# A change to a kernel

A Trainium2 kernel in raw Bass. Each change is traced through the code before it is run; then its result is given, and at the end why.

## The inputs

From the reference program:

~~~python
D_MODEL = 1024
BATCH = 1
SEQ = 128
DEPTH = 2
DEC_BATCH = 1
DEC_SEQ = 1024
PAST_LEN = 128
GRID_W = 64
N_MIXERS = 2
N_HYENA = (DEPTH + 1) // 2
N_SSD = DEPTH // 2
RMS_EPS = 1e-6
HY_SHORT_W = 3
HY_EMB = 33
HY_BANDS = (HY_EMB - 1) // 2
HY_HIDDEN = 64
HY_SHORT_DECAY_FRAC = 0.3
HY_LONG_DECAY_FRAC = 1.5
HY_DECAY_TARGET = 1e-2
HY_MAX_DECAY = math.log(HY_DECAY_TARGET) / HY_SHORT_DECAY_FRAC
HY_MIN_DECAY = math.log(HY_DECAY_TARGET) / HY_LONG_DECAY_FRAC
SSD_D_INNER = 2 * D_MODEL
SSD_HEAD_DIM = 64
SSD_HEADS = SSD_D_INNER // SSD_HEAD_DIM
SSD_GROUPS = 4
SSD_STATE = 128
SSD_CONV_W = 5
SSD_CHUNK = 128
SSD_XBC = SSD_D_INNER + 2 * SSD_GROUPS * SSD_STATE
SSD_IN = SSD_D_INNER + SSD_XBC + 2 * SSD_HEADS
N_EXPERTS = 16
EXPERT_FF = 1024
EC_FACTOR = 2
kernel_name = 'hybrid_hyena_ssd_expert_choice_dit_step'
~~~

The reference program's inputs, by name, type and shape:

~~~text
x_prompt: float32 [1, 128, 1024]
x_sample: float32 [1, 1024, 1024]
state_ssd: float32 [1, 1, 2, 32, 64, 128]
c: float32 [1, 1024]
c_ctx: float32 [1024]
norm_g: float32 [2, 2, 1024]
ada_w: float32 [2, 1024, 6144]
ada_b: float32 [2, 6144]
hy_in_w: float32 [1, 1024, 3072]
hy_in_b: float32 [1, 3072]
hy_short_w: float32 [1, 3, 3072]
hy_short_b: float32 [1, 3072]
hy_f_w1: float32 [1, 33, 64]
hy_f_b1: float32 [1, 64]
hy_f_w2: float32 [1, 64, 64]
hy_f_b2: float32 [1, 64]
hy_f_w3: float32 [1, 64, 2048]
hy_f_freq: float32 [1, 64]
hy_f_bias: float32 [1, 1024]
hy_out_w: float32 [1, 1024, 1024]
ssd_in_w: float32 [1, 1024, 5184]
ssd_conv_w: float32 [1, 5, 3072]
ssd_conv_b: float32 [1, 3072]
ssd_dt_bias: float32 [1, 2, 32]
ssd_A_log: float32 [1, 2, 32]
ssd_D: float32 [1, 32]
ssd_norm_g: float32 [1, 2048]
ssd_out_w: float32 [1, 2048, 1024]
moe_router: float32 [2, 1024, 16]
moe_w_gate: float32 [2, 16, 1024, 1024]
moe_w_up: float32 [2, 16, 1024, 1024]
moe_w_down: float32 [2, 16, 1024, 1024]
final_norm_g: float32 [1024]
~~~

## The kernel

This version passes the check below. Parts that the changes do not touch are left out, as marked.

~~~python
from contextlib import ExitStack
import numpy as np
import concourse.bass as bass
from concourse import mybir
F32 = mybir.dt.float32
F32R = mybir.dt.float32r
U32 = mybir.dt.uint32
ALU = mybir.AluOpType
ACT = mybir.ActivationFunctionType
AX = mybir.AxisListType
P = 128
D = 1024
KD = D // P
TILES = 9
CTX_ROWS = 128
LAT = 1024
# ... lines 17 to 22 stand in the diff
NFFT = 2 * LAT
HEADS = 32
HEAD = 64
INNER = 2 * D
GROUPS = 4
XBC_TILES = 24
Z_TILES = 16
EXPERTS = 16
CAP_LAT = 2 * LAT // EXPERTS
CAP_CTX = 2 * CTX_ROWS // EXPERTS
SLOTS = CAP_LAT + CAP_CTX
# ... lines 34 to 47 left out
    def __init__(self, eng, sem, base=0):
        self.eng, self.sem, self.base, self.n = eng, sem, base, 0
# ... lines 50 to 55 left out
class Mem:
    def __init__(self, nc, ctx, prefix=""):
        self.nc, self.ctx, self.prefix, self.sems = nc, ctx, prefix, []
        ctx.callback(self.clear)
    def clear(self):
        self.nc.clear_and_free_semaphores(self.sems)
        self.nc.all_engine_barrier()
    def sb(self, name, shape, dt=F32):
        return self.ctx.enter_context(self.nc.sbuf_tensor(self.prefix + name, shape, dt))
    def psum(self, name="banks"):
        return self.ctx.enter_context(self.nc.psum_tensor(self.prefix + name, [P, 8, HALF], F32))
    def sem(self, name):
        sem = self.nc.alloc_semaphore(name=self.prefix + name)
        self.sems.append(sem)
        return sem
ADA_SLOTS = 4
ADA_K = KD // ADA_SLOTS
# ... lines 73 to 75 left out
class Modulation:
    def __init__(self, io, keep, ring, rows, s_in, s_acc):
        self.keep, self.ring, self.rows, self.s_in, self.s_acc = keep, ring, rows, s_in, s_acc
        self.ada = io["ada_w"].rearrange("l (u k p) n -> p l u k n", p=P, u=ADA_SLOTS)
    def load_ahead(self, sp, n):
        at, half = n * HALF, ADA_SLOTS // 2
        for v in range(2):
            us = slice(v * half, (v + 1) * half)
            sp.dma_start(self.ahead[:, n - 1, us, :, :], self.ada[:, 0, us, :, at:at + HALF]).then_inc(self.s_ahead[n - 1][v], 16)
    def load(self, sp, n):
        layer, at = n // 12, n % 12 * HALF
        for u in range(ADA_SLOTS):
            if n:
                sp.wait_ge(self.s_acc, (ADA_SLOTS * (n - 1) if n > FRONT_PIECES else 0) + u + 1)
            sp.dma_start(self.ring[:, u, :, :], self.ada[:, layer, u, :, at:at + HALF]).then_inc(self.s_in[u], 16)
    def product(self, pe, n, out):
        ahead = 1 <= n < FRONT_PIECES
        ring = self.ahead[:, n - 1, :, :, :] if ahead else self.ring
# ... lines 94 to 108 left out
def phase_front(nc, io, keep):
    mod = keep["modulation"]
    rows = mod.rows
    with ExitStack() as ctx:
        m = Mem(nc, ctx, "front_")
        RING = 3
# ... lines 115 to 125 left out
        xr, pos, xn, junk = work[:, 0:RING, :], work[:, 3:5, :], work[:, 5:7, :], work[:, 7, :]
        hf = m.sb("h", [P, HF, KD, P])
        st = m.sb("stats", [P, 2, 3])
        pb = keep["first_banks"]
# ... lines 130 to 141 left out
        s_gain = m.sem("gain_ready")
        s_x = [m.sem(f"x_in{b}") for b in range(RING)]
        s_pos = [m.sem(f"pos_in{b}") for b in range(2)]
        s_add = m.sem("x_added")
        s_sq = m.sem("squared")
        s_rt = m.sem("root")
        s_rc = m.sem("reciprocal")
        s_xn = m.sem("scaled")
        s_xt = m.sem("x_transposed")
# ... lines 151 to 170 left out
        with nc.Block() as block:
            @block.sync
            def _(sp):
                sp.dma_start(cond_rows[0:8, :], io["c_ctx"].rearrange("(k p) -> k p", p=P)).then_inc(s_c, 16)
                sp.dma_start(cond_rows[8:16, :], io["c"][0].rearrange("(k p) -> k p", p=P)).then_inc(s_c, 16)
                filt.load(sp)
                mod.load(sp, 0)
                for n in range(1, FRONT_PIECES):
                    mod.load_ahead(sp, n)
                for t in range(TILES):
                    b = t % RING
                    if t >= RING:
                        sp.wait_ge(s_xn, t - RING + 1)
                    sp.dma_start(xr[:, b, :], src(t)).then_inc(s_x[b], 16)
                    if t:
                        if t >= 3:
                            sp.wait_ge(s_add, t - 2)
                        sp.dma_start(pos[:, t % 2, :], io["pos"][(t - 1) * P:t * P, :]).then_inc(s_pos[t % 2], 16)
                    if t in WEIGHTS_BEHIND:
                        hyena_weights(sp, io, keep, t - WEIGHTS_BEHIND[0])
                hyena_weights(sp, io, keep, 2)
                mod.load(sp, FRONT_PIECES)
            @block.gpsimd
            def _(pool):
                for n, name in enumerate(("hy_f_b1", "hy_f_b2", "hy_f_freq")):
                    for half in range(2):
                        pool.dma_start(stage[F_ROW + n:F_ROW + n + 1, 3, half * HY_HID:(half + 1) * HY_HID], io[name]
                                       ).then_inc(s_stage, 16)
                for n, (source, at, cnt) in enumerate(keep["param_rows"]):
                    pool.dma_start(stage[at[1]:at[1] + cnt, at[0], :], source).then_inc(s_stage, 16)
                pool.dma_start(d_all[:, :], io["ssd_D"].partition_broadcast(P)).then_inc(s_d, 16)
            @block.scalar
            def _(act):
# ... lines 204 to 216 left out
                def tile_evict(t):
# ... lines 218 to 222 left out
                    for k in range(0, ACT_K):
                        gain, shift = args(t, k)
# ... lines 225 to 295 left out
            def _(dve):
# ... lines 297 to 318 left out
                def tile_evict(t):
# ... lines 320 to 322 left out
                    for k in range(ACT_K, KD):
                        gain, shift = args(t, k)
# ... lines 325 to 372 left out
def phase_norm(nc, io, keep, layer):
    x_rows = io["x_dram"].rearrange("(t p) d -> t p d", p=P)
    with ExitStack() as ctx:
        m = Mem(nc, ctx, f"norm{layer}_")
        RING = 4
        xr = m.sb("x", [P, RING, D])
        xn = m.sb("xn", [P, 2, D])
        junk = m.sb("junk", [P, D])
# ... lines 381 to 388 left out
        st = m.sb("stats", [P, 2, 3])
        pb = keep["ssd_banks"]
        s_x = [m.sem(f"x_in{b}") for b in range(RING)]
        s_warm = m.sem("root_table_in")
        s_sq = m.sem("squared")
        s_rt = m.sem("root")
        s_rc = m.sem("reciprocal")
# ... lines 396 to 407 left out
            def _(sp):
                for t in range(TILES):
                    b = t % RING
                    if t >= RING:
                        sp.wait_ge(s_xn, t - RING + 1)
                    sp.dma_start(xr[:, b, :], x_rows[t]).then_inc(s_x[b], 16)
                    if t == LOADS_BEHIND:
                        ssd_first(sp, io, keep)
# ... lines 416 to 536 left out
        pb = keep["first_banks"]
        s_hi, s_lo = keep["s_hy_lead"], keep["s_hy_rest"]
        s_mm = m.sem("projected")
        s_zero = m.sem("pads_zero")
# ... lines 541 to 552 left out
        s_gain = m.sem("gain_columns_ready")
# ... lines 554 to 742 left out
            def _(pool):
                for blk in range(LAST_BLOCK):
                    pool.wait_ge(s_cv, 3 * blk + 3)
                    store_x0(pool, blk, s_x0[blk % 2])
                    pool.wait_ge(s_ur, 3 * (blk + 1))
                    store_u(pool, blk, s_us[blk % 2])
                for b in range(2):
                    pool.wait_ge(s_x0[b], 64 - 16 * b)
                    pool.wait_ge(s_us[b], 64 - 16 * b)
# ... lines 752 to 758 left out
class Filter:
    PIECES = 3
    WIDTH = FOLD // PIECES
    def __init__(self, nc, m, io, filt, prm, columns, later, mod):
        self.io, self.filt, self.col = io, filt, columns
        self.bias, self.freq = [prm[:, 3, F_ROW + n:F_ROW + n + 1] for n in range(2)], prm[:, 3, F_ROW + 2:F_ROW + 3]
        with ExitStack() as until_lead:
            self.z, arg, turns = [until_lead.enter_context(nc.sbuf_tensor("filter_" + name, shape, F32)) for name, shape in
                                  (("clock", [HY_EMB, TAPS]), ("angle", [P, FOLD]), ("turns", [P, FOLD]))]
            mod.ahead = until_lead.enter_context(nc.sbuf_tensor("pieces_ahead", [P, FRONT_PIECES - 1, ADA_SLOTS, ADA_K, HALF], F32))
# ... lines 769 to 780 left out
        io, s_in = self.io, self.s_in
        eng.dma_start(self.z[:, :], io["zfeat"]).then_inc(s_in, 16)
        eng.dma_start(self.w1[:, :], io["hy_f_w1"][0]).then_inc(s_in, 16)
        for half in range(2):
# ... lines 785 to 848 left out
    at = slice(h * HALF, (h + 1) * HALF)
# ... lines 850 to 859 left out
def phase_long_conv(nc, io, keep):
    with ExitStack() as ctx:
        m = Mem(nc, ctx, "conv_")
        with ExitStack() as rounded:
            rates, win_r, ut_r, taps_r, z_r, kf_ctx_r = [
                rounded.enter_context(nc.sbuf_tensor("conv_rounded_" + name, shape, F32R)) for name, shape in CONV_TILES]
# ... lines 866 to 883 left out
        pb = m.psum()
# ... lines 885 to 905 left out
        s_g = m.sem("g_ready")
# ... lines 907 to 1236 left out
            def _(pool):
                for h in range(2):
                    if h:
                        pool.wait_ge(s_iv, h * CT_HALF)
                    for a, b in zip(FWD_PIECES, FWD_PIECES[1:]):
                        pool.dma_start(rates[:, a:b], io["fwd"][:, a:b]).then_inc(s_fwd, 16)
class Router:
    COLS = 32
    BATCHES = ((0, 5), (5, TILES))
    def __init__(self, m, io, keep, layer, pb, turn_bank, part_bank, small_bank):
        self.io, self.keep, self.layer = io, keep, layer
# ... lines 1248 to 1258 left out
        self.st = m.sb("stats", [P, 2, 3])
# ... lines 1260 to 1262 left out
        self.junk = m.sb("junk", [P, D])
        self.s_wr = m.sem("router_in")
        self.s_pad = m.sem("router_padded")
        self.s_add = m.sem("adder_ready")
        self.s_vec = m.sem("vectors_in")
        self.s_sq = m.sem("squared")
        self.s_rt = m.sem("root")
# ... lines 1270 to 1284 left out
        io, layer = self.io, self.layer
# ... lines 1286 to 1364 left out
    def rows(self, dve, ch, t, x):
        b, c = t % 2, CTX if t == 0 else LATENT
        st, hr, vec = self.st, self.hr, self.vec
# ... lines 1368 to 1396 left out
def phase_hyena_out(nc, io, keep):
    x_rows = io["x_dram"].rearrange("(t p) d -> t p d", p=P)
    with ExitStack() as ctx:
        m = Mem(nc, ctx, "hyout_")
        G_RING = 3
# ... lines 1402 to 1409 left out
        pb = m.psum()
# ... lines 1411 to 1413 left out
        s_g = [m.sem(f"g_in{b}") for b in range(G_RING)]
# ... lines 1415 to 1418 left out
        s_x = [m.sem(f"x_in{b}") for b in range(3)]
# ... lines 1420 to 1431 left out
        with nc.Block() as block:
# ... lines 1433 to 1464 left out
            def _(act):
# ... lines 1466 to 1471 left out
                for half in range(2):
                    act.wait_ge(s_w[half], 16)
                    for piece in range(W_PIECES):
                        ks, cols = weight_piece(half, piece)
# ... lines 1476 to 1493 left out
            def _(pool):
                for t in range(TILES):
                    pool.wait_ge(s_sum, t + 1)
                    pool.dma_start(x_rows[t], xr[:, t % 3, :]).then_inc(s_st[t % 3], 16)
                    router.store(pool, t)
                for b in range(3):
                    pool.wait_ge(s_st[b], 48)
                router.stored(pool)
# ... lines 1502 to 1533 left out
            def _(dve):
                ch = Chain(dve, router.s_dve)
                def rest_of_weights(half):
                    for piece in range(W_PIECES):
                        ks, cols = weight_piece(half, piece)
# ... lines 1539 to 1588 left out
    name, half = (("moe_w_gate", 0), ("moe_w_up", 0), ("moe_w_gate", 1), ("moe_w_up", 1),
                  ("moe_w_down", 0), ("moe_w_down", 1))[j]
    return io[name][layer].rearrange("e (k p) n -> p e k n", p=P)[:, expert, :, half * HALF:(half + 1) * HALF]
class Choice:
    def __init__(self, m, keep, pb):
        SEG = 64 + EXPERTS
        self.keep, self.pb = keep, pb
# ... lines 1596 to 1605 left out
        pb, keep, vals, idxf, four = self.pb, self.keep, self.vals, self.idxf, self.four
# ... lines 1607 to 1613 left out
    def choose(self, dve, ch):
# ... lines 1615 to 1617 left out
        for r in range(CAP_LAT // 8):
            now, then = cur[:, r % 2, :], cur[:, 1 - r % 2, :]
            eight = slice(8 * r, 8 * r + 8)
# ... lines 1621 to 1625 left out
        ch.step(dve.tensor_scalar(late[:, 1, :], idxf[32:32 + EXPERTS, ::-1], float(HALF), None, ALU.add))
        ch.step(dve.tensor_copy(ctx_top[:, 0, :], vals[64:SEG, 0:CAP_CTX]))
        ch.link(dve.tensor_copy(ctx_top[:, 1, :], idxf[64:SEG, 0:CAP_CTX]))
        first = slice(0, EXPERTS)
# ... lines 1630 to 1634 left out
        for n in range(2):
            ch.step(dve.tensor_copy(four[:, n, :, 0:CAP_CTX],
                                    ctx_top[:, n, :].unsqueeze(1).broadcast_to([EXPERTS, 4, CAP_CTX])))
        ch.link(dve.tensor_tensor(idxf[first, :], idxf[first, :], late[:, 1, :], ALU.add))
        dve.memset(early[0:1, 0:1], 0.0).then_inc(self.s_top, 1)
    def tables(self, dve):
        keep, pb = self.keep, self.pb
        dve.memset(keep["idx_lat"][:, EXPERTS:], 0)
        dve.memset(keep["idx_ctx"][:, EXPERTS:], 0)
# ... lines 1644 to 1649 stand in the diff
            dve.tensor_scalar(keep["idx_quarter"][:, j, :], pb[0:CAP_CTX, 0, 48:48 + EXPERTS], 4.0, float(j),
                              ALU.mult, ALU.add)
def phase_choose(nc, io, keep, layer):
    with ExitStack() as ctx:
        m = Mem(nc, ctx, f"choose{layer}_")
        pb = m.psum()
        choice = Choice(m, keep, pb)
        s_dve = m.sem("dve")
        with nc.Block() as block:
            @block.sync
            def _(sp):
                for j in range(PIECES):
                    sp.dma_start(keep["ring"][:, j, :, :], expert_piece(io, layer, j, 0)).then_inc(keep["s_ring"][j], 16)
            @block.tensor
            def _(pe):
                choice.turn(pe)
            @block.vector
            def _(dve):
                ch = Chain(dve, s_dve)
                choice.choose(dve, ch)
                choice.tables(dve)
def phase_route(nc, io, keep, layer):
    x_rows = io["x_dram"].rearrange("(t p) d -> t p d", p=P)
    h_rows = io["h_dram"].rearrange("(t p) d -> t p d", p=P)
    with ExitStack() as ctx:
        m = Mem(nc, ctx, f"route{layer}_")
        H_RING = 3
        COLS = 32
        BATCHES = ((0, 5), (5, TILES))
        xr = m.sb("x", [P, TILES, D])
        hr = m.sb("h", [P, H_RING, D])
        junk = m.sb("junk", [P, D])
# ... lines 1682 to 1686 left out
        st = m.sb("stats", [P, 3, TILES])
# ... lines 1688 to 1692 left out
        pb = m.psum()
# ... lines 1694 to 1698 left out
        s_x = [m.sem(f"x_in{t}") for t in range(TILES)]
        s_sq = m.sem("squared")
        s_rt = m.sem("root")
        s_dve = m.sem("dve")
        s_add = m.sem("adder_ready")
# ... lines 1704 to 1716 left out
        with nc.Block() as block:
# ... lines 1718 to 1741 left out
            def _(pool):
                for t in range(TILES):
                    pool.wait_ge(s_h, t + 1)
                    pool.dma_start(h_rows[t], hr[:, t % H_RING, :]).then_inc(s_hs[t % H_RING], 16)
            @block.scalar
            def _(act):
                def stats(t):
# ... lines 1749 to 1783 left out
            def _(pe):
# ... lines 1785 to 1816 left out
                for t in range(TILES + 2):
# ... lines 1818 to 1823 left out
                    if t == 2:
                        pe.wait_ge(s_add, 1)
# ... lines 1826 to 1832 left out
            def _(dve):
# ... lines 1834 to 1836 left out
                dve.tensor_reduce(adder[:, :], keep["ident"].rearrange("p (j f) -> p f j", f=COLS)[:, 0:EXPERTS, :], AX.X, ALU.add
                                  ).then_inc(s_add, 1)
# ... lines 1839 to 1859 left out
                def soft(n):
                    a, b = BATCHES[n]
                    dve.wait_ge(s_ex, n + 1)
                    ch.link(dve.tensor_reduce(top[:, 1, a:b], ex[:, a:b, :], AX.X, ALU.add))
                    ch.link(dve.reciprocal(top[:, 2, a:b], top[:, 1, a:b]))
                    dve.tensor_tensor(aff[:, a:b, :], ex[:, a:b, :], top[:, 2, a:b].unsqueeze(2).broadcast_to([P, b - a, EXPERTS]),
                                      ALU.mult).then_inc(s_af, 1)
                def keep_affinities(group):
                    dve.wait_ge(s_at, group + 1)
                    row, width = ((64, P), (0, HALF), (32, HALF))[group]
                    dve.tensor_copy(cur[row:row + EXPERTS, 0, 0:width], pb[0:EXPERTS, TURN_BANK, 0:width]).then_inc(s_ct, 1)
                rows(0)
                for t in range(TILES + 2):
# ... lines 1873 to 1876 left out
                    if t == BATCHES[0][1] + 1:
# ... lines 1878 to 1884 left out
                keep_affinities(2)
                dve.wait_ge(s_ct, 3)
# ... lines 1887 to 1897 stand in the diff
        hid_parts = m.sb("hid_parts", [P, 2, KD, CAP_LAT], F32R)
        hid_ctx = m.sb("hid_ctx", [P, KD, 32])
        wd = m.sb("down_parts", [P, 2, 2, KD, HALF], F32R)
        yr = m.sb("yr", [P, D])
        yc = m.sb("yc", [P, QUARTER])
        g2 = m.sb("g2", [P, D])
        g2c = m.sb("g2_ctx", [P, QUARTER])
        pb = m.psum()
        ring = keep["ring"]
        s_ring = keep["s_ring"]
        s_g2 = m.sem("gates_in")
        s_xe = m.sem("rows_gathered")
        s_tx = m.sem("rows_transposed")
        s_xt = m.sem("xt_ready")
        s_gu = m.sem("gate_up_done")
# ... lines 1913 to 1918 left out
        s_dn = m.sem("down_done")
        s_yr = m.sem("y_rows_ready")
        s_sc = m.sem("scattered")
# ... lines 1922 to 1927 stand in the diff
                sp.dma_start(g2[:, :], io["vec_dram"][layer, LATENT, V_G2:V_G2 + 1, :].partition_broadcast(P)).then_inc(s_g2, 16)
                for j in range(4):
                    sp.dma_start(g2c[32 * j:32 * j + 32, :],
                                 io["vec_dram"][layer, CTX, V_G2:V_G2 + 1, j * QUARTER:(j + 1) * QUARTER].partition_broadcast(32)
                                 ).then_inc(s_g2, 16)
                with sp.Fori(1, EXPERTS) as e:
                    for j in range(PIECES):
                        if j < 4:
                            sp.wait_ge(s_gu, e * 8 - (4 if j < 2 else 0))
# ... lines 1937 to 1942 stand in the diff
                    return bass.IndirectOffsetOnAxis(ap=keep[table][rows, e:e + 1], axis=0)
                def gather(e):
                    pool.indirect_dma_start(xe[:, :], None, io["h_dram"], at("idx_lat", e)).then_inc(s_xe, 16)
                    pool.indirect_dma_start(xc[:, :], None, io["h_dram"], at("idx_ctx", e, slice(0, CAP_CTX))).then_inc(s_xe, 16)
                gather(0)
                for e in range(EXPERTS):
                    if e:
                        pool.wait_ge(s_sc, e * 80)
# ... lines 1951 to 1967 stand in the diff
                    for k in range(KD):
                        pe.transpose(pb[:, 4 + k // 4, (k % 4) * P:(k % 4 + 1) * P], xe[:, k * P:(k + 1) * P], ident[:, :])
                    for k in range(KD):
# ... lines 1971 to 1979 stand in the diff
                        if f % 4 == 0:
                            pe.wait_ge(s_ring[2 * half], e * 16 + 16)
# ... lines 1982 to 1984 left out
                        for j in range(2):
                            for k in range(KD):
# ... lines 1987 to 1995 stand in the diff
                    for k in range(KD):
                        for j in range(4):
                            ins = pe.matmul(pb[32 * j:32 * j + 32, CTX_BANK, 0:QUARTER], hid_ctx[:, k, :],
                                            ring[:, 4 + j // 2, k, j % 2 * QUARTER:(j % 2 + 1) * QUARTER],
# ... lines 2000 to 2006 stand in the diff
                            for a, b in ((0, 0), (0, 1), (1, 0)):
# ... lines 2008 to 2013 stand in the diff
                    act.wait_ge(s_tx, e1)
                    act.activation(xt[:, 0:4, 0:CAP_LAT], pb[:, 4, :].rearrange("p (a c) -> p a c", c=P), ACT.Copy
                                   ).then_inc(s_xt, 1)
                    act.activation(xt[:, 4:8, 0:CAP_LAT], pb[:, 5, :].rearrange("p (a c) -> p a c", c=P), ACT.Copy
                                   ).then_inc(s_xt, 1)
                    act.activation(xt[:, :, CAP_LAT:SLOTS], pb[:, 6, 0:P].rearrange("p (a c) -> p a c", c=CAP_CTX), ACT.Copy
                                   ).then_inc(s_xt, 1)
                def lead(e, half, part):
                    if part == 0:
                        act.wait_ge(s_ring[4 + half], e * 16 + 16)
                    ks = slice(4 * part, 4 * part + 4)
                    act.activation(wd[:, half, 0, ks, :], ring[:, 4 + half, ks, :], ACT.Copy).then_inc(s_wh, 1)
# ... lines 2026 to 2034 stand in the diff
                        elif f >= 2:
                            act.wait_ge(s_hid, e * 16 + 2 * (f - 1))
                        act.activation(sg[:, f % 2, :], pb[:, 2 * (f % 2), 0:SLOTS], ACT.Silu).then_inc(s_sg, 1)
# ... lines 2038 to 2044 stand in the diff
                    dve.wait_ge(s_wh, e * 4 + (2 * half + part + 1))
# ... lines 2046 to 2055 stand in the diff
                        dve.tensor_tensor(hid[:, f % 2, :], up[:, 0:CAP_LAT], sg[:, f % 2, 0:CAP_LAT], ALU.mult
                                          ).then_inc(s_hid, 1)
                        dve.tensor_tensor(hid_ctx[:, f, 0:CAP_CTX], up[:, CAP_LAT:SLOTS], sg[:, f % 2, CAP_LAT:SLOTS], ALU.mult
                                          ).then_inc(s_hid, 1)
                        dve.wait_ge(s_hh, e * 8 + (f + 1))
                        dve.tensor_tensor(hid_parts[:, 1, f, :], hid[:, f % 2, :], hid_parts[:, 0, f, :].bitcast(F32),
                                          ALU.subtract).then_inc(s_hl, 1)
                        if f >= 4:
# ... lines 2064 to 2076 stand in the diff
        keep["ring"] = m.sb("ring", [P, PIECES, KD, HALF])
        keep["s_ring"] = [m.sem(f"weights_in{j}") for j in range(PIECES)]
# ... lines 2079 to 2084 stand in the diff
            phase_route(nc, io, keep, layer)
        else:
            phase_choose(nc, io, keep, layer)
        phase_experts(nc, io, keep, layer)
R_DT, R_DA, R_CUM, R_W, R_TOT = range(5)
# ... lines 2090 to 2117 left out
    at = z_tile_of(q) * P if x is None else INNER + x * P
# ... lines 2119 to 2141 left out
def phase_ssd_in(nc, io, keep):
    with ExitStack() as ctx:
# ... lines 2144 to 2156 left out
        pb = keep["ssd_banks"]
# ... lines 2158 to 2164 left out
        s_zero = m.sem("pads_zero")
# ... lines 2166 to 2181 left out
        s_out = m.sem("ctx_stored")
# ... lines 2183 to 2219 left out
        with nc.Block() as block:
            @block.sync
            def _(sp):
# ... lines 2223 to 2233 left out
                def keep_rows(g):
                    for part in range(3):
                        wait_taken(sp, unit(g, U_X[3] + part))
                    sp.dma_start(io["xrow_dram"][:, :, g * GW:(g + 1) * GW].rearrange("t p c -> p t c"), xrow).then_inc(s_xs, 16)
# ... lines 2238 to 2444 left out
                def keep_rows(n):
                    u, (t0, t1) = U_ROWS + n, ROW_PARTS[n]
                    act.wait_ge(s_unit, u + 1)
                    act.activation(S(2)[:, t0 * P:t1 * P], side(u)[0:2 * HEADS, 0:(t1 - t0) * P], ACT.Copy).then_inc(s_side[u % 2], 1)
# ... lines 2449 to 2655 left out
            def _(pool):
                for q in range(TILES_IN):
                    x, s_done = xbc_tile_of(q), s_st[q % 2]
                    if x is None:
                        pool.wait_ge(s_ev, q + 1)
                        pool.dma_start(io["z_dram"][:, :, z_tile_of(q), :].rearrange("t p c -> p t c"),
                                       out[:, q % 2, 0:TOK].rearrange("p (t c) -> p t c", c=P)).then_inc(s_done, 16)
                    else:
                        pool.wait_ge(s_si, XBC_BEFORE[q] + 1)
                        group, at = (x // 4, x % 4) if x < Z_TILES else (x % 4, 4 + (x - Z_TILES) // 4)
                        pool.dma_start(io["xbc_dram"][0, :, group, at, :], out[:, q % 2, 0:P]).then_inc(s_done, 16)
                        pool.dma_start(io["xbc_dram"][1:, :, group, at, :].rearrange("t p c -> p t c"),
                                       out[:, q % 2, LAT_AT:].rearrange("p (t c) -> p t c", c=P)).then_inc(s_done, 16)
                    if q == LEAD_IN:
                        for n in range(3):
                            wait_taken(pool, U_ROWS + n)
                        pool.dma_start(io["row_dram"].rearrange("t r l -> r t l"),
                                       S(2).rearrange("p (t l) -> p t l", l=P)).then_inc(s_cr, 16)
                for b in range(2):
                    pool.wait_ge(s_st[b], STORED_BEFORE[TILES_IN + b])
                pool.wait_ge(s_cr, 16)
def phase_scan(nc, io, keep):
    x_rows = io["x_dram"].rearrange("(t p) d -> t p d", p=P)
    N = TILES * GROUPS
    RING = 3
    with ExitStack() as ctx:
# ... lines 2682 to 2691 left out
        yc = m.sb("yc", [P, RING, 4, P])
# ... lines 2693 to 2699 left out
        st = m.sb("stats", [P, 2])
        pb = m.psum()
# ... lines 2702 to 2705 left out
        s_x = [m.sem(f"x_in{b}") for b in range(2)]
# ... lines 2707 to 2713 left out
        s_fx = m.sem("forward_exponents")
# ... lines 2715 to 2718 left out
        s_y = m.sem("y_done")
        s_yk = m.sem("y_kept")
        s_zg = m.sem("gated")
        s_sq = m.sem("squared")
        s_pj = m.sem("projected")
        s_add = m.sem("partial_sums")
        s_red = m.sem("squares_summed")
        s_ss = m.sem("norm_summed")
        s_rt = m.sem("root")
        s_rcp = m.sem("inverse_root")
# ... lines 2729 to 2739 left out
        with nc.Block() as block:
# ... lines 2741 to 2832 left out
            def _(act):
# ... lines 2834 to 2838 left out
                def decays(n):
# ... lines 2840 to 2843 left out
                    for h in range(GH):
                        col = g * GH + h
                        ins = act.activation(cum[:, r, FWD, h, :], cum[:, r, FWD, h, :], ACT.Relu,
                                             bias=rates[:, t, R_CUM, col:col + 1], scale=-1.0)
# ... lines 2848 to 2852 left out
                def square(n):
                    t, g = n // GROUPS, n % GROUPS
                    act.wait_ge(s_zg, n + 1)
                    if t:
                        act.wait_ge(s_red, t)
                    act.activation(sq[:, g, :], yc[:, n % RING, :, :].rearrange("p a l -> p (a l)"), ACT.Square).then_inc(s_sq, 1)
                def root(t):
# ... lines 2860 to 2874 left out
            def _(dve):
# ... lines 2876 to 2900 left out
                def gating(n):
                    t, g, r = n // GROUPS, n % GROUPS, n % RING
                    dve.wait_ge(s_y, n + 1)
                    if n >= RING:
                        dve.wait_ge(s_pj, n - RING + 1)
                        dve.wait_ge(s_sq, n - RING + 1)
# ... lines 2907 to 2911 left out
                    dve.tensor_tensor(yc[:, r, :, :], yc[:, r, :, :], zg[:, r, :, :], ALU.mult).then_inc(s_zg, 1)
# ... lines 2913 to 2923 left out
                def residual(t):
                    dve.wait_ge(s_rt, t + 1)
                    dve.reciprocal(st[:, 1:2], st[:, 0:1]).then_inc(s_rcp, 1)
                    dve.wait_ge(s_rcp, t + 1)
# ... lines 2928 to 2935 left out
                    dve.wait_ge(s_x[t % 2], 16 * (t // 2 + 1))
                    dve.wait_ge(s_pe, t + 1)
                    dve.tensor_tensor(xr[:, t % 2, :], xr[:, t % 2, :], tmp[:, :], ALU.add).then_inc(s_sum, 1)
                def sum_squares(t):
                    dve.wait_ge(s_sq, 4 * t + 4)
                    dve.tensor_tensor(part[:, :, :], sq[:, 0:2, :], sq[:, 2:4, :], ALU.add).then_inc(s_add, 1)
                    dve.wait_ge(s_add, 3 * t + 1)
                    dve.tensor_tensor(part[:, 0, :], part[:, 0, :], part[:, 1, :], ALU.add).then_inc(s_add, 1)
                    dve.wait_ge(s_add, 3 * t + 2)
                    dve.tensor_tensor(part[:, 1, 0:2 * P], part[:, 0, 0:2 * P], part[:, 0, 2 * P:4 * P], ALU.add).then_inc(s_add, 1)
                    dve.wait_ge(s_add, 3 * t + 3)
# ... lines 2947 to 2950 left out
                for n in range(N + 4):
# ... lines 2952 to 2959 left out
                        scale_w(n)
                    if n >= 5 and n % 4 == 1:
# ... lines 2962 to 3011 stand in the diff
        tri = m.sb("tri", [P, 5, P])
        keep = {
            "tri": tri, "ident": tri[:, 0, :],
            "eps": m.sb("eps", [P, 1]),
            "cur": m.sb("affinities", [64 + EXPERTS, 2, HALF]),
# ... lines 3017 to 3021 left out
            "s_const": ctx.enter_context(nc.semaphore("const_in")),
# ... lines 3023 to 3033 left out
        with nc.Block() as block:
            @block.sync
            def _(sp):
                sp.dma_start(tri[:, :, :], io["tri"].rearrange("p (a b) -> p a b", b=P)).then_inc(keep["s_const"], 16)
        hyena = ctx.enter_context(ExitStack())
        early = Mem(nc, hyena, "hyena_")
        with nc.sbuf_tensor("hyena_rounded_work", [P, KD * D], F32R) as rounded:
# ... lines 3041 to 3049 left out
        ring = early.sb("ring", [P, ADA_SLOTS, ADA_K, HALF])
# ... lines 3051 to 3076 left out
        with ExitStack() as ssd:
            keep["rates"] = ssd.enter_context(nc.sbuf_tensor("rates", [P, TILES, 5, 2 * HEADS], F32))
            with ExitStack() as inner:
                keep["h_parts"] = [inner.enter_context(nc.sbuf_tensor(f"h1_{part}", [P, KD, TOK], F32R))
                                   for part in ("leading", "trailing")]
                early = Mem(nc, inner, "ssd_")
# ... lines 3083 to 3090 left out
                keep["s_ssd_dt_split"] = early.sem("dt_weights_split")
                keep["ssd_banks"] = early.psum()
                phase_norm(nc, io, keep, 1)
# ... lines 3094 to 3100 stand in the diff
    q = D // 4
    omega = (1.0 / (10000.0 ** (np.arange(q, dtype=np.float32) / np.float32(q)))).astype(np.float32)
# ... lines 3103 to 3107 left out
        at = np.concatenate([np.arange(n), n - np.arange(n)])
        at[n] = 0
# ... lines 3110 to 3161 left out
    io = {n[3:]: nc.dram_tensor(n, a.shape, F32, kind="ExternalInput").ap() for n, a in arrays.items()}
# ... lines 3163 to 3169 left out
    arrays, io = lay_out(nc, inputs)
# ... lines 3171 to 3173 left out
~~~

## The check

Each version is built for the chip and then run in the instruction-level simulator with its race detector on. The run must end, and the outputs must be finite and agree with the reference within bounds. A version can fail by a data race, a semaphore race, a deadlock, NaN or inf, wrong values, a read of memory that it has not written, or a refusal by the build. The simulator fills memory that was never written with NaN and refuses most reads of bytes that still belong to an earlier tile.

## Change 1, to the kernel above

~~~diff
--- before.py
+++ after.py
@@ -17,6 +17,7 @@
 TOK = CTX_ROWS + LAT
 CTX, LATENT = 0, 1
 EPS = 1e-6
+DEPTH = 2
 HALF = 512
 HY_HID = 64
 HY_EMB = 33
@@ -1644,6 +1645,7 @@
         dve.wait_ge(self.s_it, 1)
         dve.tensor_copy(keep["gate_lat"][:, :], pb[:, 0, 0:EXPERTS])
         dve.tensor_scalar(keep["idx_lat"][:, 0:EXPERTS], pb[:, 0, 16:16 + EXPERTS], float(CTX_ROWS), None, ALU.add)
+        dve.tensor_copy(keep["idx_last"][:, :], pb[:, 0, 16 + LAST_EXPERT:16 + EXPERTS])
         dve.tensor_copy(keep["gate_ctx"][:, :], pb[:, 0, 32:32 + EXPERTS])
         dve.tensor_copy(keep["idx_ctx"][:, 0:EXPERTS], pb[0:CAP_CTX, 0, 48:48 + EXPERTS])
         for j in range(4):
@@ -1887,11 +1889,14 @@
                 choice.choose(dve, ch)
                 choice.tables(dve)
 QUARTER = D // 4
+LAST_EXPERT = EXPERTS - 1
+CTX_LOAD_AT = 6
 def phase_experts(nc, io, keep, layer):
     with ExitStack() as ctx:
         m = Mem(nc, ctx, f"moe{layer}_")
         xe = m.sb("xe", [P, D])
-        xc = m.sb("xc", [CAP_CTX, D])
+        xc_all = m.sb("xc", [P, D])
+        xc = xc_all[0:CAP_CTX, :]
         xt = m.sb("xt", [P, KD, SLOTS])
         sg = m.sb("sg", [P, 2, SLOTS])
         hid = m.sb("hid", [P, 2, CAP_LAT])
@@ -1922,6 +1927,32 @@
         s_zero = m.sem("ctx_padding_zero")
         ident = keep["ident"]
         LAT_BANK, CTX_BANK = (5, 4), 7
+        final = layer == DEPTH - 1
+        LATE = LAST_EXPERT
+        if final:
+            x_rows = io["x_dram"].rearrange("(t p) d -> t p d", p=P)
+            freed = ring[:, :, :, :].rearrange("p j k n -> p (j k n)").rearrange("p (r d) -> p r d", d=D)
+            fx = [freed[:, 8, :]] + [freed[:, t, :] for t in range(TILES - 1)]
+            gain, junk = freed[:, 9, :], xc_all
+            fst = m.sb("final_stats", [P, 3, TILES + 2])
+            rst = m.sb("last_stats", [P, 5])
+            s_fx = [m.sem(f"x_in{t}") for t in range(TILES)]
+            s_gain = m.sem("final_gain_in")
+            s_fsq = m.sem("squared")
+            s_frt = m.sem("root")
+            s_frc = m.sem("reciprocal")
+            s_fy = m.sem("y_ready")
+            s_fy0 = m.sem("ctx_y_ready")
+            s_out = m.sem("y_stored")
+            s_xl = m.sem("last_rows_gathered")
+            s_add = m.sem("last_rows_added")
+            s_lsq = m.sem("last_rows_squared")
+            s_leps = m.sem("first_half_of_squares")
+            s_lrt = m.sem("last_rows_root")
+            s_lrc = m.sem("last_rows_reciprocal")
+            s_ly = m.sem("last_rows_ready")
+            s_ls = m.sem("last_rows_stored")
+            BATCHES = ((1, 6), (6, TILES))
         with nc.Block() as block:
             @block.sync
             def _(sp):
@@ -1937,6 +1968,22 @@
                         else:
                             sp.wait_ge(s_dn, e * 3 - 1)
                         sp.dma_start(ring[:, j, :, :], expert_piece(io, layer, j, e)).then_inc(s_ring[j], 16)
+                if final:
+                    sp.wait_ge(s_sc, LATE * 80)
+                    sp.wait_ge(s_gu, LATE * 8 + 4)
+                    for t in range(1, TILES):
+                        sp.dma_start(fx[t], x_rows[t]).then_inc(s_fx[t], 16)
+                    sp.wait_ge(s_gu, LATE * 8 + 8)
+                    sp.dma_start(gain, io["final_norm_g"].rearrange("(a d) -> a d", a=1).partition_broadcast(P)).then_inc(s_gain, 16)
+                    for t in range(1, TILES):
+                        if t == CTX_LOAD_AT:
+                            sp.wait_ge(s_sc, LATE * 80 + 64)
+                            sp.dma_start(fx[0], x_rows[0]).then_inc(s_fx[0], 16)
+                        sp.wait_ge(s_fy, t)
+                        sp.dma_start(io["y_sample"][0, (t - 1) * P:t * P, :], fx[t]).then_inc(s_out, 16)
+                    sp.wait_ge(s_fy0, 1)
+                    sp.dma_start(io["y_prompt"][0], fx[0]).then_inc(s_out, 16)
+                    sp.wait_ge(s_out, 16 * TILES)
             @block.gpsimd
             def _(pool):
                 def at(table, e, rows=slice(0, P)):
@@ -1951,17 +1998,32 @@
                         pool.wait_ge(s_xe, (e + 1) * 32)
                         pool.drain()
                     pool.wait_ge(s_tx, e + 1)
-                    gather(e + 1)
+                    if e < LATE:
+                        gather(e + 1)
+                    elif final:
+                        pool.indirect_dma_start(xe[:, :], None, io["x_dram"], at("idx_lat", e)).then_inc(s_xl, 16)
+                        for t in range(1, TILES):
+                            pool.wait_ge(s_fx[t], 16)
+                        pool.wait_ge(s_xl, 16)
                     pool.wait_ge(s_yr, e * 3 + 1)
                     for j in range(4):
                         pool.indirect_dma_start(io["x_dram"].rearrange("t (a c) -> (t a) c", a=4),
                                                 bass.IndirectOffsetOnAxis(ap=keep["idx_quarter"][:, j, e:e + 1], axis=0),
                                                 yc[32 * j:32 * j + CAP_CTX, :], None, compute_op=ALU.add).then_inc(s_sc, 16)
-                    pool.wait_ge(s_yr, e * 3 + 3)
-                    pool.indirect_dma_start(io["x_dram"], at("idx_lat", e), yr[:, :], None, compute_op=ALU.add
-                                            ).then_inc(s_sc, 16)
-                pool.wait_ge(s_sc, EXPERTS * 80)
-                pool.wait_ge(s_xe, (EXPERTS + 1) * 32)
+                    if final and e == LATE:
+                        pool.wait_ge(s_ly, 1)
+                        pool.wait_ge(s_out, 16 * (TILES - 1))
+                        pool.indirect_dma_start(io["y_sample"][0], bass.IndirectOffsetOnAxis(ap=keep["idx_last"][:, 0:1], axis=0),
+                                                xe[:, :], None).then_inc(s_ls, 16)
+                        pool.wait_ge(s_sc, e * 80 + 64)
+                        pool.wait_ge(s_ls, 16)
+                    else:
+                        pool.wait_ge(s_yr, e * 3 + 3)
+                        pool.indirect_dma_start(io["x_dram"], at("idx_lat", e), yr[:, :], None, compute_op=ALU.add
+                                                ).then_inc(s_sc, 16)
+                if not final:
+                    pool.wait_ge(s_sc, EXPERTS * 80)
+                pool.wait_ge(s_xe, EXPERTS * 32)
             @block.tensor
             def _(pe):
                 def turn_rows():
@@ -1971,9 +2033,7 @@
                         ins = pe.transpose(pb[:, 6, k * CAP_CTX:(k + 1) * CAP_CTX], xc[:, k * P:(k + 1) * P],
                                            ident[0:CAP_CTX, 0:CAP_CTX])
                     ins.then_inc(s_tx, 1)
-                pe.wait_ge(s_xe, 32)
-                turn_rows()
-                with pe.Fori(0, EXPERTS) as e:
+                def expert(e, last):
                     pe.wait_ge(s_xt, e * 3 + 3)
                     for f in range(KD):
                         half, col = f // 4, (f % 4) * P
@@ -1987,9 +2047,11 @@
                                 ins = pe.matmul(pb[:, 2 * (f % 2) + j, 0:SLOTS], ring[:, 2 * half + j, k, col:col + P],
                                                 xt[:, k, :], start=(k == 0), stop=(k == KD - 1))
                         ins.then_inc(s_gu, 1)
-                    pe.wait_ge(s_xe, e * 32 + 64)
+                    if not last:
+                        pe.wait_ge(s_xe, e * 32 + 64)
                     pe.wait_ge(s_yr, e * 3)
-                    turn_rows()
+                    if not last:
+                        turn_rows()
                     pe.wait_ge(s_hid, e * 16 + 16)
                     pe.wait_ge(s_ring[4], e * 16 + 16)
                     pe.wait_ge(s_ring[5], e * 16 + 16)
@@ -2000,7 +2062,8 @@
                                             start=(k == 0), stop=(k == KD - 1))
                     ins.then_inc(s_dn, 1)
                     pe.wait_ge(s_hl, e * 8 + 8)
-                    pe.wait_ge(s_xt, e * 3 + 6)
+                    if not last:
+                        pe.wait_ge(s_xt, e * 3 + 6)
                     pe.wait_ge(s_wl, e * 4 + 4)
                     for half in range(2):
                         for k in range(KD):
@@ -2008,6 +2071,11 @@
                                 ins = pe.matmul(pb[:, LAT_BANK[half], :], hid_parts[:, a, k, :], wd[:, half, b, k, :],
                                                 start=(k == 0 and a + b == 0), stop=(k == KD - 1 and a == 1))
                         ins.then_inc(s_dn, 1)
+                pe.wait_ge(s_xe, 32)
+                turn_rows()
+                with pe.Fori(0, LATE) as e:
+                    expert(e, False)
+                expert(LATE, True)
             @block.scalar
             def _(act):
                 def keep_rows(e1):
@@ -2026,9 +2094,35 @@
                 def hidden(e, f):
                     act.wait_ge(s_hid, e * 16 + (2 * f + 1))
                     act.activation(hid_parts[:, 0, f, :], hid[:, f % 2, :], ACT.Copy).then_inc(s_hh, 1)
-                keep_rows(1)
-                with act.Fori(0, EXPERTS) as e:
+                def square(t):
+                    act.wait_ge(s_fx[t], 16)
+                    if t != 1:
+                        act.wait_ge(s_fsq, t - 1 if t else TILES - 1)
+                    act.activation(junk[:, :], fx[t], ACT.Square, accum_out=fst[:, 0, t:t + 1]).then_inc(s_fsq, 1)
+                def roots(a, b, squares):
+                    act.wait_ge(s_fsq, squares)
+                    act.activation(fst[:, 1, a:b], fst[:, 0, a:b], ACT.Sqrt, bias=keep["eps"][:, 0:1], scale=1.0 / D
+                                   ).then_inc(s_frt, 1)
+                def finish():
+                    for t in range(3, 6):
+                        square(t)
+                    roots(1, 6, 5)
+                    for t in range(6, TILES):
+                        square(t)
+                    roots(6, TILES, TILES - 1)
+                    for half in range(2):
+                        act.wait_ge(s_add, half + 1)
+                        cols = slice(half * HALF, (half + 1) * HALF)
+                        act.activation(yr[:, cols], xe[:, cols], ACT.Square, accum_out=rst[:, half:half + 1]).then_inc(s_lsq, 1)
+                    act.wait_ge(s_leps, 1)
+                    act.wait_ge(s_lsq, 2)
+                    act.activation(rst[:, 3:4], rst[:, 1:2], ACT.Sqrt, bias=rst[:, 2:3], scale=1.0 / D).then_inc(s_lrt, 1)
+                    square(0)
+                    roots(0, 1, TILES)
+                def expert(e, last):
                     for f in range(KD):
+                        if last and final and f in (5, 6):
+                            square(f - 4)
                         act.wait_ge(s_gu, e * 8 + (f + 1))
                         if f == 0:
                             act.wait_ge(s_hid, e * 16)
@@ -2038,7 +2132,14 @@
                         hidden(e, f)
                         if 3 <= f < 7:
                             lead(e, (f - 3) // 2, (f - 3) % 2)
-                    keep_rows(e + 2)
+                    if not last:
+                        keep_rows(e + 2)
+                keep_rows(1)
+                with act.Fori(0, LATE) as e:
+                    expert(e, False)
+                expert(LATE, True)
+                if final:
+                    finish()
             @block.vector
             def _(dve):
                 def rest(e, half, part):
@@ -2046,10 +2147,51 @@
                     ks = slice(4 * part, 4 * part + 4)
                     dve.tensor_tensor(wd[:, half, 1, ks, :], ring[:, 4 + half, ks, :], wd[:, half, 0, ks, :].bitcast(F32),
                                       ALU.subtract).then_inc(s_wl, 1)
-                dve.wait_ge(s_g2, 80)
-                dve.memset(hid_ctx[:, :, :], 0.0).then_inc(s_zero, 1)
-                dve.wait_ge(s_zero, 1)
-                with dve.Fori(0, EXPERTS) as e:
+                def roots(n, a, b):
+                    dve.wait_ge(s_frt, n)
+                    dve.reciprocal(fst[:, 2, a:b], fst[:, 1, a:b]).then_inc(s_frc, 1)
+                    if n == 1:
+                        dve.wait_ge(s_gain, 16)
+                    dve.wait_ge(s_frc, n)
+                def scale(t):
+                    dve.scalar_tensor_tensor(fx[t], fx[t], fst[:, 2, t:t + 1], gain, ALU.mult, ALU.mult
+                                             ).then_inc(s_fy if t else s_fy0, 1)
+                def add_row(half):
+                    cols = slice(half * HALF, (half + 1) * HALF)
+                    if half == 0:
+                        dve.wait_ge(s_xl, 16)
+                    dve.wait_ge(s_yr, LATE * 3 + half + 2)
+                    dve.tensor_tensor(xe[:, cols], xe[:, cols], yr[:, cols], ALU.add).then_inc(s_add, 1)
+                def finish():
+                    roots(1, 1, 6)
+                    scale(1)
+                    scale(2)
+                    rows_of(LATE, 0)
+                    add_row(0)
+                    for t in range(3, 6):
+                        scale(t)
+                    dve.wait_ge(s_lsq, 1)
+                    dve.tensor_scalar(rst[:, 2:3], rst[:, 0:1], 1.0 / D, EPS, ALU.mult, ALU.add).then_inc(s_leps, 1)
+                    rows_of(LATE, 1)
+                    add_row(1)
+                    roots(2, 6, TILES)
+                    scale(6)
+                    scale(7)
+                    dve.wait_ge(s_lrt, 1)
+                    dve.reciprocal(rst[:, 4:5], rst[:, 3:4]).then_inc(s_lrc, 1)
+                    scale(8)
+                    dve.wait_ge(s_lrc, 1)
+                    dve.scalar_tensor_tensor(xe[:, :], xe[:, :], rst[:, 4:5], gain, ALU.mult, ALU.mult).then_inc(s_ly, 1)
+                    roots(3, 0, 1)
+                    scale(0)
+                def column(table, e):
+                    return keep[table][:, e:e + 1] if isinstance(e, int) else keep[table][:, bass.ds(e, 1)]
+                def rows_of(e, half):
+                    cols = slice(half * HALF, (half + 1) * HALF)
+                    dve.wait_ge(s_dn, e * 3 + (half + 2))
+                    dve.scalar_tensor_tensor(yr[:, cols], pb[:, LAT_BANK[half], :], column("gate_lat", e),
+                                             g2[:, cols], ALU.mult, ALU.mult).then_inc(s_yr, 1)
+                def expert(e, last):
                     for f in range(KD):
                         dve.wait_ge(s_sg, e * 8 + (f + 1))
                         up = pb[:, 2 * (f % 2) + 1, :]
@@ -2064,13 +2206,19 @@
                             rest(e, (f - 4) // 2, f % 2)
                     dve.wait_ge(s_sc, e * 80)
                     dve.wait_ge(s_dn, e * 3 + 1)
-                    dve.scalar_tensor_tensor(yc[:, :], pb[:, CTX_BANK, 0:QUARTER], keep["gate_ctx"][:, bass.ds(e, 1)],
+                    dve.scalar_tensor_tensor(yc[:, :], pb[:, CTX_BANK, 0:QUARTER], column("gate_ctx", e),
                                              g2c[:, :], ALU.mult, ALU.mult).then_inc(s_yr, 1)
-                    for half in range(2):
-                        cols = slice(half * HALF, (half + 1) * HALF)
-                        dve.wait_ge(s_dn, e * 3 + (half + 2))
-                        dve.scalar_tensor_tensor(yr[:, cols], pb[:, LAT_BANK[half], :], keep["gate_lat"][:, bass.ds(e, 1)],
-                                                 g2[:, cols], ALU.mult, ALU.mult).then_inc(s_yr, 1)
+                    if last and final:
+                        finish()
+                    else:
+                        for half in range(2):
+                            rows_of(e, half)
+                dve.wait_ge(s_g2, 80)
+                dve.memset(hid_ctx[:, :, :], 0.0).then_inc(s_zero, 1)
+                dve.wait_ge(s_zero, 1)
+                with dve.Fori(0, LATE) as e:
+                    expert(e, False)
+                expert(LATE, True)
 def mixture(nc, io, keep, layer):
     with ExitStack() as ctx:
         m = Mem(nc, ctx, f"mix{layer}_")
@@ -2079,6 +2227,7 @@
         keep["idx_lat"] = m.sb("idx_lat", [P, EXPERTS + 1], U32)
         keep["idx_ctx"] = m.sb("idx_ctx", [CAP_CTX, EXPERTS + 1], U32)
         keep["idx_quarter"] = m.sb("idx_quarter", [CAP_CTX, 4, EXPERTS], U32)
+        keep["idx_last"] = m.sb("idx_last", [P, 1], U32)
         keep["gate_lat"] = m.sb("gate_lat", [P, EXPERTS])
         keep["gate_ctx"] = m.sb("gate_ctx", [P, EXPERTS])
         if layer:
@@ -2962,50 +3111,6 @@
                         sum_squares(n // 4 - 1)
                     if n >= 7 and n % 4 == 3:
                         residual(n // 4 - 1)
-def phase_final(nc, io, keep):
-    x_rows = io["x_dram"].rearrange("(t p) d -> t p d", p=P)
-    with ExitStack() as ctx:
-        m = Mem(nc, ctx, "final_")
-        x = m.sb("x", [P, TILES, D])
-        squares = m.sb("squares", [P, TILES, D])
-        g = m.sb("gain", [P, D])
-        st = m.sb("stats", [P, TILES, 3])
-        s_x = [m.sem(f"x_in{t}") for t in range(TILES)]
-        s_g = m.sem("gain_in")
-        s_sq = m.sem("squared")
-        s_root = m.sem("root_ready")
-        s_rcp = m.sem("reciprocal_ready")
-        s_y = m.sem("y_ready")
-        s_out = m.sem("y_stored")
-        with nc.Block() as block:
-            @block.sync
-            def _(sp):
-                sp.dma_start(x[:, 0, :], x_rows[0]).then_inc(s_x[0], 16)
-                sp.dma_start(g[:, :], io["final_norm_g"].rearrange("(a d) -> a d", a=1).partition_broadcast(P)).then_inc(s_g, 16)
-                for t in range(1, TILES):
-                    sp.dma_start(x[:, t, :], x_rows[t]).then_inc(s_x[t], 16)
-                for t in range(TILES):
-                    sp.wait_ge(s_y, t + 1)
-                    dst = io["y_prompt"][0] if t == 0 else io["y_sample"][0, (t - 1) * P:t * P, :]
-                    sp.dma_start(dst, x[:, t, :]).then_inc(s_out, 16)
-                sp.wait_ge(s_out, 16 * TILES)
-            @block.scalar
-            def _(act):
-                for t in range(TILES):
-                    act.wait_ge(s_x[t], 16)
-                    act.activation(squares[:, t, :], x[:, t, :], ACT.Square, accum_out=st[:, t, 0:1]).then_inc(s_sq, 1)
-                    act.wait_ge(s_sq, t + 1)
-                    act.activation(st[:, t, 1:2], st[:, t, 0:1], ACT.Sqrt, bias=keep["eps"][:, 0:1], scale=1.0 / D
-                                   ).then_inc(s_root, 1)
-            @block.vector
-            def _(dve):
-                dve.wait_ge(s_g, 16)
-                for t in range(TILES):
-                    dve.wait_ge(s_root, t + 1)
-                    dve.reciprocal(st[:, t, 2:3], st[:, t, 1:2]).then_inc(s_rcp, 1)
-                    dve.wait_ge(s_rcp, t + 1)
-                    dve.scalar_tensor_tensor(x[:, t, :], x[:, t, :], st[:, t, 2:3], g[:, :], ALU.mult, ALU.mult
-                                             ).then_inc(s_y, 1)
 def build(nc, io):
     with ExitStack() as ctx:
         m = Mem(nc, ctx)
@@ -3094,7 +3199,6 @@
                 phase_ssd_in(nc, io, keep)
             phase_scan(nc, io, keep)
         mixture(nc, io, keep, 1)
-        phase_final(nc, io, keep)
 def shape_constants():
     r = np.arange(P)
     tri = np.stack([r[:, None] == r, r[:, None] <= r, r[:, None] > r, r[:, None] >= r, r[:, None] < r], 1)
~~~

### Trace

1. Hunks in order.
 - Constants `DEPTH = 2`, `LAST_EXPERT` = 15 and `CTX_LOAD_AT` = 6.
 - `tables` copies PSUM column 31 into a new `idx_last`.
 - `xc` becomes a 16-row view of `xc_all` [128,1024].
 - Under `final`: `fx`, `gain` and `junk` as views, new `fst` and `rst`, about 25 semaphores.
 - SP adds loads of x rows, the gain and stores to `y_sample`/`y_prompt`, the stores on `s_out`.
 - Pool peels the last gather and replaces the last latent scatter by one into `y_sample`.
 - PE, ACT and DVE peel expert 15; ACT and DVE gain `finish`.
 - `mixture` allocates `idx_last`; `phase_final` and its call go.

2. Views over the ring. Each piece has 8 × 512 = 4096 floats, four rows of 1024, so six pieces hold rows 0 to 23. `fx[1..8]` are rows 0 to 7, pieces 0 and 1. `fx[0]` and `gain` are rows 8 and 9, inside piece 2. Could the loads overwrite live weights? Gate/up products f = 0..3 use pieces 0 and 1, and SP waits `s_gu, LATE * 8 + 4` = 124. Pieces 2 and 3 serve f = 4..7, and the gain load waits for 128. The increment sits on the matmul itself, which the Trainium skill's PSUM page gives as a completion signal. Nothing live is overwritten.

3. x_dram reads. Experts 0 to 14 each add 4 × 16 + 16 = 80 to `s_sc`, so `sp.wait_ge(s_sc, LATE * 80)` = 1200 means every earlier scatter has landed. Pool's gather of x rows into `xe` comes behind `s_sc, e * 80` for e = 15, also 1200. The context scatter of expert 15 then follows waits on every `s_fx[t]`, t = 1..8, and on `s_xl`. The load of `fx[0]` waits for 1200 + 64 = 1264, and no fifth `s_sc` increment is issued in that trip. These reads and writes are ordered.

4. Gather counts. gather(0) and gather(1..15) make 16 × 32 = 512 on `s_xe`; Pool's trip-15 wait is (15+1)·32 = 512, and the end wait is `EXPERTS * 32` = 512. PE in trip 14 waits 14·32 + 64 = 512, then transposes expert 15's rows, making `s_tx` 16. Pool waits for 16 before refilling `xe`. The peel keeps all counts, and DVE's `s_yr` reaches 46 (yc), 47 and 48 through `rows_of`.

5. `junk` is `xc_all`. The last reader of its 16 rows is the transpose for `s_tx` 16; ACT itself waits for that in `keep_rows(16)` before any `square`. Successive squares write the same junk: t = 2 waits `s_fsq` 1, t = 8 waits 7, t = 0 waits 8. Roots wait for 5, 8 and 9 squares. No unordered rewrite remains.

6. Last rows. `add_row(half)` waits `s_xl` 16 and `s_yr` 47 or 48, then adds into `xe`. ACT squares each half into `yr` only after `s_add`, and DVE writes the other half of `yr` in disjoint columns. `rst[:, 2:3]` is read behind `s_leps`, `rst[:, 1:2]` behind `s_lsq` 2, and the reciprocal behind `s_lrt`. The in-place scaling of `xe` waits `s_lrc`, which follows both squares. Each column is written before its read.

7. Deadlock question: SP stops at t = 6 on `s_sc` 1264. Pool's context scatters need `s_yr` 46, which DVE gives before `finish`, and the eight x loads, all issued earlier. ACT's `square(1)` at f = 5 needs `s_fx[1]`, which needs `s_gu` 124 from PE, already past f = 3. DVE's `roots(1, ...)` needs ACT's five squares and the gain behind `s_gu` 128. No cycle appears.

8. The scatter into `y_sample` must land after the plain stores of the same rows. Pool does:
 `pool.wait_ge(s_ly, 1)` then `pool.wait_ge(s_out, 16 * (TILES - 1))`, that is 128.
SP increments `s_out` by 16 for each of the eight latent stores, and then once more:
 `sp.dma_start(io["y_prompt"][0], fx[0]).then_inc(s_out, 16)`.
Is the ninth store held back until Pool has passed 128? SP waits only `s_fy0` 1 before it. `s_fy0` comes from `scale(0)` on DVE, after `roots(3, 0, 1)`, which needs `s_frt` 3 from ACT's `roots(0, 1, TILES)`, which needs `square(0)`, which needs `s_fx[0]`. That load needs `s_sc` 1264. None of these waits on `s_ls`, on Pool's pass of 128, or on completion of the latent stores. SP itself waits on `s_out` only at the very end, for 144.

9. Real numbers for that wait. The context store can be in flight beside latent stores. Eight latent stores give 128 only if all finish; seven complete ones plus the context store also give 112 + 16 = 128. Could one queue's order close this? The Trainium skill's DMA page states that completion is not FIFO per issuing engine, that each of up to 16 SDMA engines posts its own +1, and that two DMAs in flight on one semaphore can let a wait pass early. So the value 128 can be met by different increments. `s_ly` gives no help: it follows the scalings on DVE, not the stores' landing.

10. The consequence: Pool may issue its scatter of expert 15's rows while a latent store to the same `y_sample` rows is outstanding. The older row could land last. In an ordinary run the context store comes late, so wrong values would be unlikely; an order-based detector needs only the missing edge. The semaphore ambiguity is met at the wait, before the overlap it permits.

11. Remaining places. `idx_last` is written in `tables` at each layer before `phase_experts`; its values omit the 128 offset, fitting `y_sample[0]`. Column `16 + 15` = 31 gives the [P,1] shape. `xc_all` has the same free size as before; `fst` is 132 bytes and `rst` 20. `fx[t]` is rescaled only after its root, hence after its square. The Fori bodies of PE, ACT and DVE run 15 trips plus a Python trip; `column` picks an int slice there. `phase_final`'s waits went with its own buffers, and `s_out` 144 still holds SP to the end.

12. Weighing: data flow, counts and order elsewhere close. The one open place is Pool's `s_out` wait for 128 on a semaphore that a ninth, unordered DMA also increments. The forecast is a semaphore race at that wait; a detector that takes one queue's increments in order would let it pass.

Verdict before the run: it fails with a semaphore race (chance of passing: 20 in 100).

### Result

The version failed with a semaphore race.

~~~text
SemaphoreRace: Pool (I-19383) waits for semaphore $139 moe1_y_stored >= 128, which can be met by SP (I-18921) (incremented it to 16), SP (I-18923) (incremented it to 32), SP (I-18925) (incremented it to 48), SP (I-18927) (incremented it to 64), SP (I-18929) (incremented it to 80), SP (I-18933) (incremented it to 96), SP (I-18935) (incremented it to 112), SP (I-18937) (incremented it to 128) and also by SP (I-18921) (incremented it to 16), SP (I-18923) (incremented it to 32), SP (I-18925) (incremented it to 48), SP (I-18927) (incremented it to 64), SP (I-18929) (incremented it to 80), SP (I-18935) (incremented it to 112), SP (I-18937) (incremented it to 128), SP (I-18939) (incremented it to 144): on hardware the wait may pass after either.
~~~

## Trying a fix

Steps 8 and 9 found this fault: Pool's wait for `moe1_y_stored` >= 128 is the one on `s_out`, and I-18939, reaching 144, is the `y_prompt` store that can replace I-18933. That store needs a semaphore of its own, with SP's end wait split.

~~~diff
--- before.py
+++ after.py
@@ -1945,4 +1945,5 @@
             s_fy0 = m.sem("ctx_y_ready")
             s_out = m.sem("y_stored")
+            s_out0 = m.sem("ctx_y_stored")
             s_xl = m.sem("last_rows_gathered")
             s_add = m.sem("last_rows_added")
@@ -1983,6 +1984,7 @@
                         sp.dma_start(io["y_sample"][0, (t - 1) * P:t * P, :], fx[t]).then_inc(s_out, 16)
                     sp.wait_ge(s_fy0, 1)
-                    sp.dma_start(io["y_prompt"][0], fx[0]).then_inc(s_out, 16)
-                    sp.wait_ge(s_out, 16 * TILES)
+                    sp.dma_start(io["y_prompt"][0], fx[0]).then_inc(s_out0, 16)
+                    sp.wait_ge(s_out, 16 * (TILES - 1))
+                    sp.wait_ge(s_out0, 16)
             @block.gpsimd
             def _(pool):
~~~

Only the eight latent stores now raise `s_out`, so 128 needs all of them and the scatter follows every store to `y_sample`. SP still waits for all nine stores, through 128 and 16. The patch adds one semaphore and no new dependency between engines, so no cycle arises. The remaining risk is a second fault hidden behind this wait, such as the last scatter or its values; steps 3 to 7 and 11 leave that small. Chance of passing: 90 in 100.

The patched version passed the check.

The run confirms that with the context store on `s_out0` the patched version passes the check; it was not run on a chip. The patch cures the fault: 128 on `s_out` now takes all eight latent stores. It gives up no overlap and no part of the change, and costs one semaphore. SP still waits for all nine stores, so no other printed place needs mending.

## Why change 1 failed

An increment that a wait did not count is safe when it is ordered after that wait or after the increments that the wait counted; the context store's is ordered after neither, and it can replace a latent store's. In `phase_final` the same nine stores shared `s_out`, but its only wait was for the full `16 * TILES`. By the Trainium skill's DMA page a chip is exposed too: a late latent store could overwrite a scattered row with its value from before expert 15's addition.

The trace in hindsight. The forecast of a semaphore race was right, and steps 8 and 9 decided it. Step 12 left open that a detector which "takes one queue's increments in order would let it pass"; the result settles that this one does not assume such order. Step 10's overwrite of a scattered row was not seen in any run. The patched version passed with only the semaphore of the context store and SP's end wait changed.

To carry over. When a change adds a wait for part of a semaphore's total, check whether any increment outside the awaited group raises the same semaphore without being ordered after that wait or after the increments that it counts; issue order on one queue does not decide which DMAs filled the count.
